# A change to a kernel

A Trainium2 kernel in raw Bass. Each change is traced through the code before it is run; then its result is given, and at the end why.

## The inputs

From the reference program:

~~~python
D_MODEL = 1024
BATCH = 1
SEQ = 512
DEPTH = 1
DEC_BATCH = 8
DEC_SEQ = 8
PAST_LEN = 2048
PAGE_SIZE = 128
SSM_WIDTH = D_MODEL // 2
SSM_GROUP = 16
SSM_GROUPS = SSM_WIDTH // SSM_GROUP
SSM_STATE = 64
DT_MIN = 0.001
DT_MAX = 0.1
SWA_HEADS = 8
SWA_KV_HEADS = 2
SWA_REP = SWA_HEADS // SWA_KV_HEADS
SWA_HEAD_DIM = 64
SWA_WIDTH = SWA_HEADS * SWA_HEAD_DIM
SWA_KV_WIDTH = SWA_KV_HEADS * SWA_HEAD_DIM
WINDOW = 128
REL_BUCKETS = 32
REL_MAX_DIST = 128
MEM_TOKENS = 256
MEM_HEADS = 4
MEM_HEAD_DIM = 128
MEM_WIDTH = MEM_HEADS * MEM_HEAD_DIM
N_BRANCHES = 3
IN_SPLITS = (SSM_WIDTH, SWA_WIDTH, SWA_KV_WIDTH, SWA_KV_WIDTH, MEM_WIDTH)
IN_COLS = sum(IN_SPLITS) + N_BRANCHES * D_MODEL
N_EXPERT_GROUPS = 4
EXPERTS_PER_GROUP = 8
N_EXPERTS = N_EXPERT_GROUPS * EXPERTS_PER_GROUP
TOP_K_IN_GROUP = 2
D_EXPERT = D_MODEL // 4
EPS = 1e-6
NEG_INF = -1e30
kernel_name = 'hybrid_s5_swa_sink_memx_hmoe_step'
~~~

The reference program's inputs, by name, type and shape:

~~~text
x_prompt: float32 [1, 512, 1024]
x_sample: float32 [8, 8, 1024]
cache_swa_k: float32 [1, 8, 128, 2, 64]
cache_swa_v: float32 [1, 8, 128, 2, 64]
state_ssm_re: float32 [1, 8, 32, 64]
state_ssm_im: float32 [1, 8, 32, 64]
cache_mem_k: float32 [1, 8, 256, 4, 128]
cache_mem_v: float32 [1, 8, 256, 4, 128]
mem_prompt: float32 [1, 256, 1024]
norm1_g: float32 [1, 1024]
w_in: float32 [1, 1024, 4864]
lam_re: float32 [1, 32, 64]
lam_im: float32 [1, 32, 64]
log_dt: float32 [1, 32]
bm_re: float32 [1, 32, 64, 16]
bm_im: float32 [1, 32, 64, 16]
cm_re: float32 [1, 32, 16, 64]
cm_im: float32 [1, 32, 16, 64]
d_skip: float32 [1, 512]
w_glu: float32 [1, 512, 512]
b_glu: float32 [1, 512]
sinks: float32 [1, 8]
rel_table: float32 [32, 8]
mem_norm_g: float32 [1, 1024]
w_mem_kv: float32 [1, 1024, 1024]
w_br_ssm: float32 [1, 512, 1024]
w_br_swa: float32 [1, 512, 1024]
w_br_mem: float32 [1, 512, 1024]
w_out: float32 [1, 1024, 1024]
norm2_g: float32 [1, 1024]
w_rg: float32 [1, 1024, 4]
b_rg: float32 [1, 4]
w_rexp: float32 [1, 1024, 32]
b_rexp: float32 [1, 32]
w_e_gate: float32 [1, 32, 1024, 256]
w_e_up: float32 [1, 32, 1024, 256]
w_e_down: float32 [1, 32, 256, 1024]
final_norm_g: float32 [1024]
~~~

## The kernel

This version passes the check below. Parts that the changes do not touch are left out, as marked.

~~~python
from contextlib import ExitStack
# ... lines 2 to 7 stand in the diff
ACT = mybir.ActivationFunctionType
AX = mybir.AxisListType.X
P = 128
D = 1024
KT = D // P
NP_, NB, NQ = 512, 8, 8
T = NP_ + NB * NQ
TT = 5
ROWS = [128, 128, 128, 128, 64]
TH = T // 2
G, CH, ST = 32, 16, 64
L = 8
NC = T // L
# ... lines 21 to 31 left out
WB = 2048
NBLOCKS = 34
RING = 4
# ... lines 35 to 37 left out
O_W = 0
O_X = 8192
O_TH = 12800
O_Z = 17408
O_O = 19712
O_H = O_Z
O_Q = 24320
O_UG = 26624
O_KT = 28928
O_KV = 29504
O_RS, O_EPS, O_KTS = 30784, 30800, 30816
O_ID = 31360
O_ONE = 31488
O_SM = 31616
# ... lines 52 to 58 stand in the diff
S_A8 = 640
S_SC = 768
S_ST = 896
A_VT, A_Y, A_UC, A_TAIL = O_A, O_A + 4096, O_A + 8704, O_A + 12800
A_US = A_TAIL
A_KS = A_TAIL + 2560
A_S = A_TAIL
SLOTS = PC + NB + 1 + NB
A_ZERO = A_TAIL + 5184
A_UP = A_TAIL
A_XR = [O_A + 1024 * t for t in range(4)] + [O_A + 8704]
O_XG, O_DG = O_O, O_UG
A_MK, A_MV = O_A, O_A + 2048
A_MKV, A_KMT, A_SB, A_SKT = O_A + 4096, O_A + 6144, O_A + 7168, O_A + 7444
A_SC, A_PT, A_BI, A_SV, A_SVN = O_A + 8532, O_A + 10580, O_A + 12628, O_A + 14676, O_A + 15700
A_QZ, A_QS, A_SEL = O_A + 16724, O_A + 17748, O_A + 18004
# ... lines 75 to 80 stand in the diff
M_R = O_TH + 2416
M_XG, M_XGT = 22528, 24576
M_THE, M_HID, M_HT, M_YO = 26624, 27136, 27648, 28160
M_IDX = 30208
# ... lines 85 to 94 stand in the diff
        for i in range(first, end + 1):
            chunks += [("gu", i, h, x) for h in range(2) for x in range(2)] if i < end else []
            chunks += [("d", i - 1, 0, x) for x in range(2)] if i > first else []
    return chunks
CHUNKS = plan_chunks()
CHUNK_AT = {name: n for n, name in enumerate(CHUNKS)}
N_MAIN = 6 * NPAIR
# ... lines 102 to 115 left out
assert 10 * OVER <= 40 * TT
assert _at[0] <= O_Z
def plan_jobs():
# ... lines 119 to 122 left out
    jobs += [f"g{j}" for j in range(EARLY)]
    jobs += [f"Z{i}" for i in range(4)] + [f"mm{i}" for i in range(4)] + ["kmT"]
# ... lines 125 to 134 left out
    for t in range(TT - 1):
        jobs += [f"w0{t}"] + ([f"rk{t - 2}"] if t >= 2 else []) + [f"w1{t}"]
        jobs += ([f"x2T{t - 1}"] if t >= 1 else []) + ([f"tb{t - 2}"] if t >= 2 else [])
        jobs += [f"w2{t}"] + ([f"lg{t - 1}"] if t >= 1 else []) + [f"w3{t}"]
    jobs += ["w04", "rk2", "x2T3", "tb2", "w24", "lg3", "x2T4", "lg4", "rk3", "tb3", "rk4", "tb4", "cnt"]
    return {j: i for i, j in enumerate(jobs)}
EARLY = 4
# ... lines 142 to 148 stand in the diff
    return PIECES[first:first + FILL[step]] if step < len(FILL) else PIECES[first:]
def piece_block(piece):
# ... lines 151 to 156 stand in the diff
SAMPLE = [n for n, unit in enumerate(UNITS) if unit[0] in ("ws", "ms")]
SWA = [n for n, unit in enumerate(UNITS) if unit[0] in ("w", "ws")]
J = plan_jobs()
def build(nc, small, ssm, h0, xT, x, memT, mem, wstream, wexp, bias, sbias, skT, sv, mkT, mv, cache_k, cache_v,
          const, rows, wr, out_y, out_kvp, out_mem, out_sk, out_sv, out_ssm):
    u_d = nc.dram_tensor("u_rows", [T, 512], F32)
    k_d = nc.dram_tensor("k_pad", [G, CH, 240], F32)
    kvs_d = nc.dram_tensor("kv_sample", [64, 256], F32)
    x2_d = nc.dram_tensor("xn2_rows", [T, D], F32)
    y_d = nc.dram_tensor("expert_rows", [PAIRS, D], F32)
    def regions(name, dtype):
        tensors = []
        with ExitStack() as stack:
# ... lines 170 to 188 stand in the diff
        ps_ready = sem("ps_ready")
        ps_free = [sem(f"ps_free{i}") for i in range(4)]
        vec_step, act_step = sem("vec_step"), sem("act_step")
        w_ready = [sem(f"w_ready{i}") for i in range(RING)]
# ... lines 193 to 199 stand in the diff
        rs_ready, diag_ready = sem("rs_ready"), sem("diag_ready")
        u_sb, kv_sb, kT_sb, kts_sb, q_sb = (sem(n) for n in ("u_sb", "kv_sb", "kT_sb", "kts_sb", "q_sb"))
        u_out, kvs_out, kz_out = sem("u_out"), sem("kvs_out"), sem("kz_out")
        exp_ssm, trig, ang_ready, par_ready = sem("exp_ssm"), sem("trig"), sem("ang_ready"), sem("par_ready")
        zero_set, y_built, vt_built = sem("zero_set"), sem("y_built"), sem("vt_built")
        ks_sb, vt_sb, ug_sb = sem("ks_sb"), sem("vt_sb"), sem("ug_sb")
        scan, scanned = sem("scan"), sem("scanned")
        yc_sb, gelu_in, gelu_th, zc_ready, z_sb = sem("yc_sb"), sem("gelu_in"), sem("gelu_th"), sem("zc_ready"), sem("z_sb")
        qm_sb, memn, memsq, mkv_sb, kmT_sb, thg_sb, zz_ready = (sem(n) for n in (
            "qm_sb", "memn", "memsq", "mkv_sb", "kmT_sb", "thg_sb", "zz_ready"))
        qz_ready, sel_ready = sem("qz_ready"), sem("sel_ready")
        stat_ready, exp_ready, p_ready, pt_ready, o_sb = (sem(n) for n in (
            "stat_ready", "exp_ready", "p_ready", "pt_ready", "o_sb"))
        ld_kv = [sem(f"ld_kv{i}") for i in range(4)]
        gate_sb, gate_used, h_ready = sem("gate_sb"), sem("gate_used"), sem("h_ready")
        ss2, rt_ready, x2_ready, x2T_sb, gate_d, gate_e, m_onehot, oh_ready, idx_ready = (
# ... lines 216 to 221 stand in the diff
        x2_out = [sem(f"x2_out{i}") for i in range(2)]
        ew_ready = [sem(f"ew_ready{i}") for i in range(NSLOT)]
        ew_used = sem("ew_used")
        xg_ready = [sem(f"xg_ready{i}") for i in range(2)]
        y_sent = [sem(f"y_sent{i}") for i in range(2)]
        xt_ps, xT_sb, gu_ps, th_ready, hid_ready, hT_ps, hT_sb, y_ps, y_copied = (
            sem(n) for n in ("xt_ps", "xT_sb", "gu_ps", "th_ready", "hid_ready", "hT_ps", "hT_sb", "y_ps", "y_copied"))
        ssf, rootf, y_sum, y_done, y_st = (sem(n) for n in ("ssf", "rootf", "y_sum", "y_done", "y_st"))
        out_st = sem("out_st")
        block = ctx.enter_context(nc.Block())
        def pair(job):
            return J[job] % 4
        def filled(eng, job):
            eng.wait_ge(ps_ready, J[job] + 1)
# ... lines 236 to 240 left out
        def gate_slot(j):
            return O_UG + j * T if j < EARLY else O_PW + (j % 3) * T
# ... lines 243 to 257 left out
        @block.sync
        def _(sp):
            sp.dma_start(at(O_SM, (1, N_SMALL)), small).then_inc(ld["small"], 16)
            for s in range(RING):
                sp.dma_start(at(O_W + s * WB, (1, WB)), wstream[s]).then_inc(w_ready[s], 16)
                if s == 0:
                    sp.wait_ge(ld_xT[3], 16)
                if s == 1:
                    for t in range(TT):
                        R = ROWS[t]
                        sp.dma_start(at(A_XR[t], (1, D), pn=R), x[t * 128:t * 128 + R, :]).then_inc(ld_row[t], 16)
                    sp.dma_start(at(A_XR[4], (1, D), p0=64, pn=64), x[512:576, :]).then_inc(ld_row[4], 16)
            with sp.Fori(1, NBLOCKS // RING) as r:
                for s in range(RING):
                    sp.wait_ge(w_used, r * RING + (s + 1 - RING))
                    sp.dma_start(at(O_W + s * WB, (1, WB)), wstream[r * RING + s]).then_inc(w_ready[s], 16)
            for b in range(NBLOCKS // RING * RING, NBLOCKS):
                sp.wait_ge(w_used, b + 1 - RING)
                sp.dma_start(at(O_W + (b % RING) * WB, (1, WB)), wstream[b]).then_inc(w_ready[b % RING], 16)
            def chunk(n, e):
                kind, i, h, x = CHUNKS[n]
                o = 4096 if kind == "d" else 2048 * h
                sp.dma_start(at(SLOTS_E[n % NSLOT], (1, 2048)), wexp[e, :, o:o + 2048]).then_inc(ew_ready[n % NSLOT], 16)
            filled(sp, f"O{len(UNITS) - 1}")
# ... lines 282 to 287 stand in the diff
            for n in range(10, 14):
                sp.wait_ge(w_used, NBLOCKS - 13 + n)
                chunk(n, 2 * CHUNKS[n][1] + CHUNKS[n][3])
            filled(sp, f"lg{TT - 1}")
            sp.wait_ge(x2_out[0], 48)
            sp.wait_ge(x2_out[1], 32)
            for n in range(14, N_MAIN):
                wait_pos(sp, ew_used, n + 1 - NSLOT)
                chunk(n, 2 * CHUNKS[n][1] + CHUNKS[n][3])
            with sp.If(overflow(sp) > 0):
                for n in range(N_MAIN, len(CHUNKS)):
                    j = 2 * (CHUNKS[n][1] - NPAIR) + CHUNKS[n][3]
                    e = sp.value_load(at(M_IDX + 256 + j, (1, 1), pn=1).bitcast(I32), min_val=0, max_val=NE - 1)
                    sp.wait_ge(ew_used, n + 1 - NSLOT)
                    chunk(n, e)
                for s in range(2):
                    sp.wait_ge(y_sent[s], 16 * (NPAIR_ALL // 2))
            for s in range(2):
                sp.wait_ge(y_sent[s], 16 * (NPAIR // 2))
            sp.dma_start(at(M_GF, (1, D)), bass.AP(rows.tensor, rows.offset + D, [[0, P], [1, D]])).then_inc(ld["gf"], 16)
            for t in range(TT):
                R = ROWS[t]
                for k in range(2):
                    sp.dma_start(at(A_WG + t * 2048 + k * D, (1, D), pn=R),
                                 y_d[k * T + t * 128:k * T + t * 128 + R, :]).then_inc(ld_row[t], 16)
            for t in range(TT):
                R = ROWS[t]
                sp.wait_ge(y_done, t + 1)
                sp.dma_start(out_y[t * 128:t * 128 + R, :], at(O_H + t * D, (1, D), pn=R)).then_inc(y_st, 16)
            sp.wait_ge(y_st, 16 * TT)
        @block.tensor
        def _(pe):
            blocks_taken = [0]
            def take(job):
                if J[job] >= 4:
                    pe.wait_ge(ps_free[pair(job)], J[job] // 4)
            def weights():
                b = blocks_taken[0]
                blocks_taken[0] += 1
                pe.wait_ge(w_ready[b % RING], 16 * (b // RING + 1))
                return O_W + (b % RING) * WB
            owed = []
            def signed(ins):
                if owed:
                    ins.then_inc(*owed.pop(0))
# ... lines 333 to 338 stand in the diff
                take(job)
                p = pair(job)
                for half in range(2):
                    for kt in range(kts):
                        if job == "q0" and half == 0:
                            pe.wait_ge(xn_ready, kt + 1)
                        last = mm(pat(p, half * 512, (1, TH)), at(w + kt * wstep, (1, 128)),
                                  at(src + kt * T + half * TH, (1, TH)), start=(kt == 0), stop=(kt == kts - 1))
                return last
            def rows_of(job, off, w, wn, n, src, t, kts=KT, wstep=None, srcw=T):
                wstep = wn if wstep is None else wstep
                R = ROWS[t]
                for kt in range(kts):
                    if job == "u0" and off == 0:
                        pe.wait_ge(gx_ready, kt + 1)
                    last = mm(pat(pair(job), off, (1, n), pn=R), at(src + kt * srcw + t * 128, (1, R)),
                              at(w + kt * wstep, (1, n)), start=(kt == 0), stop=(kt == kts - 1))
                return last
            def side_by_side(job, src, ws):
                for kt in range(KT):
                    for i, (w, n) in enumerate(ws):
                        last = mm(pat(pair(job), 0, (1, n), p0=64 * i, pn=64), at(src + kt * T + 512, (1, 64)),
                                  at(w + kt * 256, (1, n)), start=(kt == 0), stop=(kt == KT - 1))
# ... lines 362 to 370 left out
            for t in range(2, TT - 1):
                take(f"u{t}")
# ... lines 373 to 375 left out
            take("u4")
# ... lines 377 to 379 left out
            take("rsb")
            for t in range(TT):
                R = ROWS[t]
                last = mm(pat(pair("rsb"), t * 128, (1, R)), at(O_ONE, (1, 128), pn=R), at(O_DG + t * 128, (1, R), pn=R),
# ... lines 384 to 386 left out
            for t in range(TT - 1):
                take(f"kv{t}")
                rows_of(f"kv{t}", 0, w, 256, 256, O_XG, t).then_inc(ps_ready, 1)
            take("kv4")
# ... lines 391 to 394 left out
            take("kT")
# ... lines 396 to 399 left out
            for m in range(4):
                if m % 2 == 0:
                    w = weights()
                columns(f"q{m}", w + (m % 2) * 128, 256, O_X, KT).then_inc(ps_ready, 1)
# ... lines 404 to 406 left out
            for i in range(8):
                take(f"K{i}")
                for n in range(4):
                    g = 4 * i + n
                    last = mm(pat(pair(f"K{i}"), n * 128, (1, 128), pn=CH), at(O_TH + 2048 + g * CH, (1, CH)),
# ... lines 412 to 414 left out
            for i in range(4):
                take(f"VT{i}")
                for n in range(8):
                    last = turn_tile(pat(pair(f"VT{i}"), n * 128, (1, 128)),
                                               at(O_O + (8 * i + n) * 128, (1, 128)), ident)
                last.then_inc(ps_ready, 1)
            for i in range(4):
                pe.wait_ge(up_sb, i + 1)
                take(f"U{i}")
# ... lines 424 to 437 left out
            for d in range(8):
                if d % 2 == 0:
                    w = weights()
                columns(f"g0{d}", w + (d % 2) * 128, 256, O_X, KT).then_inc(ps_ready, 1)
                if d % 2:
                    owed.append((w_used, 1))
            for m in range(4):
                if m % 2 == 0:
                    w = weights()
                columns(f"qm{m}", w + (m % 2) * 128, 256, O_X, KT).then_inc(ps_ready, 1)
# ... lines 448 to 451 left out
            for i in range(4):
                take(f"Y{i}")
                for n in range(8):
                    g = 8 * i + n
                    dst = pat(pair(f"Y{i}"), n * 128, (1, 128), pn=NC)
# ... lines 457 to 459 left out
            for j in range(EARLY):
                if j % 2 == 0:
                    w = weights()
                columns(f"g{j}", w + (j % 2) * 128, 256, O_X, KT).then_inc(ps_ready, 1)
# ... lines 464 to 489 left out
            for m in range(4):
                columns(f"G{m}", w + m * 128, 512, O_Z, 4).then_inc(ps_ready, 1)
            owed.append((w_used, 1))
            def scores(n):
# ... lines 494 to 516 left out
                else:
                    pe.wait_ge(qz_ready, 2)
                    for b4 in range(4):
                        pe.wait_ge(ld_kv[b4], 16 * (2 * a + 1))
                    for h in range(MH):
                        for b4 in range(4):
                            last = mm(pat(p, 0, (1, MEM), p0=32 * b4, pn=32), at(A_QZ + (4 * a + b4) * 128 + h * 32, (1, 32)),
                                      at(A_MK + b4 * 1024 + h * MEM, (1, MEM)), start=(h == 0), stop=(h == MH - 1))
                last.then_inc(ps_ready, 1)
            def turn(n):
                kind, a, b = UNITS[n]
                pe.wait_ge(p_ready, n + 1)
                take(f"T{n}")
# ... lines 530 to 536 left out
                elif kind == "ws":
# ... lines 538 to 545 left out
            def outputs(n):
                kind, a, b = UNITS[n]
                pe.wait_ge(pt_ready, n + 1)
                take(f"O{n}")
                p = pair(f"O{n}")
                pt = A_PT + (n % 2) * 1024
                if kind == "w":
                    kbs = 2 if a else 1
                    for kb in range(kbs):
                        for side in range(2):
                            last = mm(pat(p, 0, (1, 256), p0=64 * side, pn=64),
                                      at(O_KV + (a - (kbs - 1) + kb) * 256 + 128 + 64 * b, (1, 64)),
                                      at(pt + kb * 512 + side * 256, (1, 256)), start=(kb == 0), stop=(kb == kbs - 1))
                elif kind == "m":
                    for h in range(MH):
                        for kb in range(2):
                            last = mm(pat(p, h * 128, (1, 128)), at(A_MKV + kb * 1024 + 512 + h * 128, (1, 128)),
                                      at(pt + kb * 512 + h * 128, (1, 128)), start=(kb == 0), stop=(kb == 1))
                elif kind == "ws":
                    pe.wait_ge(ld["svn"], 16)
                    pe.wait_ge(svn_ready, 16)
                    for kv in range(2):
                        for hf in range(2):
                            for b4 in range(4):
                                bb, row = 4 * hf + b4, (kv * 2 + hf) * 128 + b4 * 32
                                dst = pat(p, hf * 128 + kv * 64, (1, 64), p0=32 * b4, pn=32)
                                mm(dst, at(pt + row, (1, 32)), at(A_SV + bb * 128 + kv * 64, (1, 64)), start=True, stop=False)
                            for b4 in range(4):
                                bb, row = 4 * hf + b4, (kv * 2 + hf) * 128 + b4 * 32
                                dst = pat(p, hf * 128 + kv * 64, (1, 64), p0=32 * b4, pn=32)
                                last = mm(dst, at(pt + 512 + row, (1, 32), pn=8),
                                          at(A_SVN + bb * 128 + kv * 64, (1, 64), pn=8), start=False, stop=True)
                else:
                    for b4 in range(4):
                        pe.wait_ge(ld_kv[b4], 16 * (2 * a + 2))
                    for kb in range(2):
                        for b4 in range(4):
                            last = mm(pat(p, 0, (1, 512), p0=32 * b4, pn=32), at(pt + kb * 128 + b4 * 32, (1, 32)),
                                      at(A_MK + b4 * 1024 + kb * 512, (1, 512)), start=(kb == 0), stop=(kb == 1))
                last.then_inc(ps_ready, 1)
            def rotate(n):
                pe.wait_ge(sel_ready, SAMPLE.index(n) + 1)
                take(f"R{n}")
# ... lines 589 to 594 left out
            pe.wait_ge(qm_sb, 4)
            pe.wait_ge(kmT_sb, 1)
            pe.wait_ge(mkv_sb, 4)
            n_units = len(UNITS)
            held, pieces_left = {}, list(PIECES)
            def piece(name):
                kind, n, blk = name[0], int(name[1:].rstrip("ab")), piece_block(name)
# ... lines 602 to 622 stand in the diff
                for b in list(held):
                    if any(piece_block(q) == b for q in pieces_left):
                        break
                    del held[b]
                    done += 1
                if done:
                    owed.append((w_used, done))
            scores(0)
            for n in range(n_units + 1):
                if n + 1 < n_units:
# ... lines 633 to 637 left out
                for q in pieces_at(n):
                    piece(q)
                if n < n_units:
                    turn(n)
            for q in pieces_at(n_units + 1):
                piece(q)
            pe.wait_ge(gate_used, 16)
            def turn_norm(t):
                R = ROWS[t]
                pe.wait_ge(h_ready, 4 * (t + 1))
                take(f"x2T{t}")
                for kt in range(KT):
                    last = turn_tile(pat(pair(f"x2T{t}"), kt * 128, (1, R)),
                                     at(O_H + t * D + kt * 128, (1, 128), pn=R), at(O_ID, (1, R), pn=R))
                last.then_inc(ps_ready, 1)
            def logits(t):
# ... lines 654 to 657 left out
                take(f"lg{t}")
                for kt in range(KT):
                    last = mm(pat(pair(f"lg{t}"), 0, (1, 40), pn=R), at(M_X2T + (t % 2) * 1024 + kt * 128, (1, R)),
                              at(M_WR + kt * 40, (1, 40)), start=(kt == 0), stop=(kt == KT - 1))
                last.then_inc(ps_ready, 1)
            def ranks(t):
                R = ROWS[t]
                pe.wait_ge(m_onehot, t + 1)
                take(f"rk{t}")
                dst = pat(pair(f"rk{t}"), 0, (1, 32), pn=R)
                last = mm(dst, at(R_TRI, (1, R), pn=R), at(R_M + t * 32, (1, 32), pn=R), start=True, stop=(t == 0))
                if t:
                    last = mm(dst, at(O_ONE, (1, R)), at(R_MC + (t - 1) * 32, (1, 32)), start=False, stop=True)
                last.then_inc(ps_ready, 1)
            def table(t):
                R = ROWS[t]
                pe.wait_ge(oh_ready, t + 1)
                take(f"tb{t}")
                for x in range(2):
                    for k in range(2):
                        last = mm(pat(pair(f"tb{t}"), 0, (1, 2 * NPAIR), p0=RB * x, pn=RB),
# ... lines 679 to 683 left out
            for t in range(TT - 1):
                for b in range(4):
                    if t == 0:
                        w_out[b] = weights()
                    take(f"w{b}{t}")
# ... lines 689 to 697 left out
            for b in (0, 2):
                take(f"w{b}4")
# ... lines 700 to 788 left out
        def _(act):
            c = Chain(act, act_step)
            fn = nc.scalar.activation
            for i in range(4):
                act.dma_start(at(O_XG + i * 2 * T, (1, 2 * T)), xT[:, i * 2 * T:(i + 1) * 2 * T]).then_inc(ld_xT[i], 16)
            act.dma_start(at(O_TH, (1, 2048)), ssm).then_inc(ld["ssm"], 16)
            act.dma_start(at(O_ID, (1, 128)), const[:, 0:128]).then_inc(ld["const"], 16)
            act.wait_ge(ld["small"], 16)
            fn(at(O_SM + S_T, (1, 32)), at(O_SM + S_LD, (1, 32)), ACT.Exp).then_inc(exp_ssm, 1)
            act.wait_ge(ang_ready, 1)
            fn(at(O_SM + S_T + 32, (1, 32)), at(O_SM + S_T + 64, (1, 32)), ACT.Exp).then_inc(exp_ssm, 1)
            fn(at(O_SM + S_T + 96, (1, 64)), at(O_SM + S_T + 160, (1, 64)), ACT.Sin).then_inc(trig, 1)
            act.wait_ge(ones_set, 2)
            for t in range(TT):
# ... lines 803 to 805 left out
                fn(at(A_Y, (1, D)), at(A_XR[t], (1, D)), ACT.Square, accum_out=at(O_RS + t, (1, 1))).then_inc(x_sq, 1)
            act.wait_ge(x_sq, TT)
            fn(at(O_RS, (1, TT)), at(O_RS, (1, TT)), ACT.Sqrt, scale=1.0 / D, bias=at(O_EPS, (1, 1))).then_inc(root_ready, 1)
# ... lines 809 to 868 left out
            act.sem_inc(gate_sb, EARLY)
# ... lines 870 to 881 left out
            for t in range(2):
                wait_pos(act, memsq, t)
                fn(at(A_MKV, (1, D)), at(A_MV + t * D, (1, D)), ACT.Square, accum_out=at(O_RS + 8 + t, (1, 1))).then_inc(memsq, 1)
            act.wait_ge(memsq, 2)
            fn(at(O_RS + 8, (1, 2)), at(O_RS + 8, (1, 2)), ACT.Sqrt, scale=1.0 / D, bias=at(O_EPS, (1, 1))).then_inc(root_ready, 1)
            act.wait_ge(rs_ready, 2)
            for i in range(4):
                filled(act, f"mm{i}")
                c.do(fn(at(A_MKV + i * 256, (1, 256)), pat(pair(f"mm{i}"), 0, (1, 256)), ACT.Copy, scale=at(O_RS + 8, (1, 1))))
                copy_out(f"mm{i}", at(A_MKV + 1024 + i * 256, (1, 256)), pat(pair(f"mm{i}"), 512, (1, 256)), mkv_sb,
# ... lines 892 to 894 left out
            for m in range(4):
                filled(act, f"G{m}")
                c.free(fn(at(A_THG + m * T, (TH, 2), (1, TH)), pat(pair(f"G{m}"), 0, (512, 2), (1, TH)), ACT.Tanh, scale=0.5,
                          bias=at(O_SM + S_BG + m, (1, 1))), f"G{m}")
            act.wait_ge(*c.last)
            act.sem_inc(thg_sb, 1)
            def stat(n, k):
                return O_SM + S_ST + (n % 2) * 28 + 4 * k
            def exponentials(n):
# ... lines 904 to 908 left out
                if kind in ("w", "ws"):
                    keys = 136 if kind == "ws" else (256 if a else 128)
                    for m in range(4):
                        fn(at(sc + m * 256, (1, keys)), at(sc + m * 256, (1, keys)), ACT.Exp,
                           bias=at(stat(n, 1) + m, (1, 1)), accum_out=at(stat(n, 3) + m, (1, 1)))
                    fn(at(stat(n, 4), (1, 4)), at(stat(n, 2), (1, 4)), ACT.Exp).then_inc(exp_ready, 1)
                else:
                    for m in range(4 if kind == "m" else 1):
                        ins = fn(at(sc + m * 256, (1, 256)), pat(pair(f"S{n}"), m * 256, (1, 256)), ACT.Exp, scale=MEM_SCALE,
# ... lines 918 to 921 left out
            def turned(n):
# ... lines 923 to 927 left out
                if kind == "ws":
                    c.do(fn(at(pt, (1, 512)), pat(p, 0, (1, 512)), ACT.Copy))
                    ins = fn(at(pt + 512, (1, 512), pn=8), pat(p, 512, (1, 512), pn=8), ACT.Copy)
                else:
                    w = 256 if kind == "ms" else (512 if kind == "w" and a == 0 else 1024)
                    ins = fn(at(pt, (1, w)), pat(p, 0, (1, w)), ACT.Copy)
# ... lines 934 to 936 left out
            def output(n):
# ... lines 938 to 940 left out
                if kind == "w":
                    ins = fn(at(O_O + 2 * b * T + a * 128, (T, 2), (1, 128)), pat(p, 0, (128, 2), (1, 128)), ACT.Copy)
                elif kind == "m":
                    ins = fn(at(O_O + 2304 + a * 128, (T, 4), (1, 128)), pat(p, 0, (128, 4), (1, 128)), ACT.Copy)
                c.free(ins, f"O{n}")
                act.wait_ge(*c.last)
                act.sem_inc(o_sb, 1)
            def rotated(n):
                kind, a, b = UNITS[n]
                if kind == "ms":
                    copy_out(f"R{n}", at(O_O + 2304 + 512 + a * 32, (NQ, 4), (T, 4), (1, NQ)),
                             pat(pair(f"R{n}"), 0, (32, 4), (8, 4), (1, NQ)), o_sb)
                    return
                filled(act, f"R{n}")
                for kv in range(2):
                    for side in range(2):
                        ins = fn(at(O_O + 2 * kv * T + 512, (NQ, NB), (T, 2), (1, NQ), p0=64 * side, pn=64),
                                 pat(pair(f"R{n}"), 8 * side, (32, NB), (16, 2), (1, NQ), p0=64 * kv, pn=64), ACT.Copy)
# ... lines 959 to 962 left out
                act.sem_inc(o_sb, 1)
            def gate_half(name):
                j, half = int(name[1:-1]), "ab".index(name[-1])
                filled(act, name)
                if j >= EARLY + 3:
                    act.wait_ge(gate_used, j - 2)
                c.free(fn(at(gate_slot(j) + half * TH, (1, TH)), pat(pair(name), 0, (1, TH)), ACT.Tanh, scale=0.5), name)
# ... lines 970 to 975 stand in the diff
                if n + 1 < n_units:
                    exponentials(n + 1)
                if n - 2 in SAMPLE:
# ... lines 979 to 987 stand in the diff
                R = ROWS[t]
                if t >= 2:
                    filled(act, f"lg{t - 2}")
                copy_out(f"x2T{t}", at(M_X2T + (t % 2) * 1024, (128, KT), (1, R)),
                         pat(pair(f"x2T{t}"), 0, (128, KT), (1, R)), x2T_sb)
            def shift(b):
                filled(act, f"w{b}4")
                fn(at(M_THE + b * 128, (1, 256), pn=64), pat(pair(f"w{b}4"), 0, (1, 256), p0=64, pn=64), ACT.Copy)\
                    .then_inc(side_ready, 1)
            for t in range(TT):
# ... lines 998 to 1007 left out
                fn(at(M_JUNK, (1, D), pn=R), at(O_H + t * D, (1, D), pn=R), ACT.Square, accum_out=ss).then_inc(ss2, 1)
                act.wait_ge(ss2, t + 1)
                fn(ss, ss, ACT.Sqrt, scale=1.0 / D, bias=at(O_EPS, (1, 1), pn=R)).then_inc(rt_ready, 1)
# ... lines 1011 to 1013 left out
            fn(last, last, ACT.Copy, scale=at(R_SS + 4, (1, 1), pn=ROWS[4])).then_inc(x2_ready, 1)
            act.wait_ge(gate_d, 1)
            fn(at(R_GE, (1, 20)), at(R_GE, (1, 20)), ACT.Exp).then_inc(gate_e, 1)
            fn(at(R_ED, (1, 5)), at(R_ED, (1, 5)), ACT.Exp).then_inc(gate_e, 1)
            def rows_turned(i):
                act.wait_ge(xt_ps, i + 1)
                wait_pos(act, gu_ps, i - 1)
                fn(at(M_XGT + (i % 2) * 1024, (1, 1024)), pat(0, 0, (1, 1024)), ACT.Copy).then_inc(xT_sb, 1)
            def hidden_turned(i):
                act.wait_ge(hT_ps, i + 1)
                wait_pos(act, y_ps, i - 1)
                fn(at(M_HT + (i % 2) * 256, (1, 256)), pat(2, 0, (1, 256)), ACT.Copy).then_inc(hT_sb, 1)
            def gate(i):
                act.wait_ge(gu_ps, i + 1)
                wait_pos(act, hid_ready, i - 1)
                fn(at(M_THE + (i % 2) * 256, (1, 256)), pat(1, (i % 2) * 512, (1, 256)), ACT.Tanh, scale=0.5)\
# ... lines 1030 to 1042 left out
            fn(at(R_SS + 15, (1, 1)), at(O_EPS, (1, 1)), ACT.Sqrt)
            for t in range(TT):
# ... lines 1045 to 1047 left out
                fn(at(M_JUNK, (1, D), pn=R), at(O_H + t * D, (1, D), pn=R), ACT.Square, accum_out=ss).then_inc(ssf, 1)
                act.wait_ge(ssf, t + 1)
                fn(ss, ss, ACT.Sqrt, scale=1.0 / D, bias=at(O_EPS, (1, 1), pn=R)).then_inc(rootf, 1)
        @block.vector
        def _(dve):
            c = Chain(dve, vec_step)
            v = nc.vector
            def sm(k, n=32, p0=0, pn=P):
                return at(O_SM + S_T + 32 * k, (1, n), p0=p0, pn=pn)
# ... lines 1057 to 1066 left out
            for kt in range(KT):
                if kt % 2 == 0:
                    dve.wait_ge(ld_xT[kt // 2], 16)
                c.do(v.tensor_scalar(at(O_XG + kt * T, (1, T)), at(O_XG + kt * T, (1, T)), at(O_SM + S_G1 + kt, (1, 1)), None,
                                     ALU.mult), gx_ready)
            op(v.tensor_scalar(at(O_SM + S_BG, (1, 4)), at(O_SM + S_BG, (1, 4)), 0.5, None, ALU.mult))
# ... lines 1073 to 1157 left out
            for hf in range(2):
                dims = ((144, 16), (CH, 9), (1, CH))
                g0 = 16 * hf
                dst = at(A_Y + g0 * 144, *dims)
# ... lines 1162 to 1234 left out
            def advance(src, dst, k):
                v.tensor_tensor(at(t1, (64, 2), (32, 2), (1, G)), at(O_SM + S_A8, (64, 2), (32, 2), (1, G)),
                                at(A_S + src, (0, 2), (CS, 2), (1, G)), ALU.mult).then_inc(scan, 1)
# ... lines 1238 to 1249 left out
            for n in range(NB):
                src, dst = (64 + n) * G, (73 + n) * G
# ... lines 1252 to 1270 left out
            dve.wait_ge(out_st, 16 * 2)
# ... lines 1272 to 1287 left out
            def maxima(n):
# ... lines 1289 to 1293 left out
                if kind in ("w", "ws"):
# ... lines 1295 to 1302 left out
                    else:
                        keys = 136
                        sc_v = at(sc, (256, 4), (1, keys))
                        sink = at(O_SM + S_SS, (1, 2), (0, 2))
# ... lines 1307 to 1318 left out
                    c.do(v.tensor_tensor(stat(n, 2), sink, stat(n, 0), ALU.subtract), stat_ready)
# ... lines 1320 to 1323 left out
            def divide(n):
                kind, a, b = UNITS[n]
                if kind in ("w", "ws"):
                    dve.wait_ge(exp_ready, SWA.index(n) + 1)
# ... lines 1328 to 1335 left out
                elif kind == "ms":
                    op(v.reciprocal(stat(n, 5, 1), stat(n, 3, 1)))
                    c.do(v.tensor_scalar(stat(n, 6), at(A_SB + 272, (1, 4)), stat(n, 5, 1), None, ALU.mult), p_ready)
                else:
                    keys = 256 if kind == "m" or a else 128
                    op(v.reciprocal(stat(n, 5), stat(n, 3)))
                    c.do(v.tensor_tensor(at(sc, (256, 4), (1, keys)), at(sc, (256, 4), (1, keys)),
                                         at(O_SM + S_ST + (n % 2) * 28 + 20, (1, 4), (0, keys)), ALU.mult), p_ready)
            def select(n):
                k, job, base = SAMPLE.index(n), f"O{n}", O_SM + S_ST + (n % 2) * 28
# ... lines 1346 to 1364 left out
            for kv in range(2):
                for side in range(2):
                    op(v.tensor_copy(at(A_QS + 8 * side, (32, NB), (16, 2), (1, NQ), p0=64 * kv, pn=64),
                                     at(O_Q + 2 * kv * T + 512, (NQ, NB), (T, 2), (1, NQ), p0=64 * side, pn=64)), False)
# ... lines 1369 to 1371 left out
            def piece(name):
# ... lines 1373 to 1375 left out
                m0 = at(O_TH + d * T, (1, T))
                gate = O_TH + d * T if kind == "c" else gate_slot(n)
                if kind == "p":
                    dve.wait_ge(gate_sb, n + 1)
                g2 = at(gate, (TH, 2), (1, TH))
                c.free(v.scalar_tensor_tensor(g2, g2, 1.0, pat(pair(name), 0, (512, 2), (1, TH)), ALU.add, ALU.mult), name)
                if kind == "p":
                    c.settle()
                    if n < 8:
# ... lines 1385 to 1390 stand in the diff
                if n + 1 < n_units:
                    maxima(n + 1)
                if n < n_units:
# ... lines 1394 to 1408 stand in the diff
                c.settle()
                dve.sem_inc(h_ready, 1)
            def add_sides(b):
# ... lines 1412 to 1418 stand in the diff
                c.free(v.scalar_tensor_tensor(h[1], at(M_THE + b * 128, (1, 256), pn=64), 0.5, h[1], ALU.mult, ALU.add), job)
                c.settle()
                dve.sem_inc(h_ready, 2)
            def inverse_norm(t):
                ss = at(R_SS + t, (1, 1), pn=ROWS[t])
                dve.wait_ge(rt_ready, t + 1)
                c.do(v.reciprocal(ss, ss), rs_last if t == TT - 1 else None)
                c.settle()
            def norm(t):
                if t == 0:
# ... lines 1429 to 1431 left out
                    c.do(v.tensor_tensor(at(M_WR, (40, KT), (1, 40)), at(M_WR, (40, KT), (1, 40)), at(M_GT, (1, KT), (0, 40)),
# ... lines 1433 to 1436 left out
                c.do(v.scalar_tensor_tensor(at(M_X2 + (t % 2) * 1024, (1, D)), at(O_H + t * D, (1, D)), at(R_SS + t, (1, 1)),
# ... lines 1438 to 1477 left out
            def add_table(t):
# ... lines 1479 to 1482 left out
                elif t < TT - 1:
# ... lines 1484 to 1488 left out
            def numbers(src, col, n):
                f, z = at(src, (1, n)), at(R_TB + 32, (1, n))
# ... lines 1491 to 1585 left out
            def combine(t):
                R = ROWS[t]
                h = at(O_H + t * D, (1, D), pn=R)
# ... lines 1589 to 1592 left out
            def finish(t):
                R = ROWS[t]
                h = at(O_H + t * D, (1, D), pn=R)
# ... lines 1596 to 1606 left out
        @block.gpsimd
        def _(pool):
            stores = [0]
            def store(dst, src):
                pool.dma_start(dst, src).then_inc(out_st, 16)
# ... lines 1612 to 1631 left out
            for s in range(L):
                pool.dma_start(at(A_VT, (128, G), (1, 128), p0=CH * s, pn=CH),
# ... lines 1634 to 1638 left out
            pool.dma_start(at(A_MK, (1, KT * MEM)), memT).then_inc(ld["memT"], 16)
# ... lines 1640 to 1656 left out
            pool.wait_ge(mkv_sb, 4)
            store(out_mem.rearrange("(t p) f -> p t f", p=128), at(A_MKV, (1024, 2), (1, 1024)))
            for a in range(2):
                for part, src in enumerate((mkT, mv)):
                    if part or a:
                        filled(pool, f"{'S' if part else 'O'}{UNITS.index(('ms', a if part else a - 1, 0))}")
                    for b4 in range(4):
# ... lines 1664 to 1671 stand in the diff
            pool.dma_start(at(R_TRI, (1, N_CONST - 128)), const[:, 128:N_CONST]).then_inc(ld["rows"], 16)
            for t in range(TT):
                R = ROWS[t]
                if t == TT - 1:
                    filled(pool, f"w2{t}")
                    nc.gpsimd.memset(at(M_XG, (1, 2048)), 0.0).then_inc(xg_clear, 1)
                if t == TT - 1:
# ... lines 1679 to 1681 left out
                    nc.gpsimd.tensor_tensor(at(M_X2, (1, D), pn=R), at(O_H + t * D, (1, D), pn=R), at(M_G2, (1, D), pn=R),
# ... lines 1683 to 1716 left out
            pool.wait_ge(out_st, 16 * stores[0])
# ... lines 1718 to 1720 left out
def kernel(**inputs):
# ... lines 1722 to 1730 left out
    small = cat([
        dup(a["lam_re"][0]), dup(a["lam_im"][0]), tile(a["log_dt"][0], (P, 1)),
        a["norm1_g"][0].reshape(KT, P).T, a["mem_norm_g"][0].reshape(KT, P).T, a["b_glu"][0].reshape(4, P).T,
# ... lines 1734 to 1741 left out
    xT = x.reshape(T, KT, P).transpose(2, 1, 0).reshape(P, -1)
    memT = a["mem_prompt"][0].reshape(MEM, KT, P).transpose(2, 1, 0).reshape(P, -1)
    w_in, w_kv = a["w_in"][0], a["w_mem_kv"][0]
    at = np.cumsum([0, 512, 512, 256, 512])
# ... lines 1746 to 1753 left out
    blocks += gate_blocks[:EARLY // 2]
# ... lines 1755 to 1759 left out
    for kind, i in BRANCH_BLOCKS:
# ... lines 1761 to 1810 left out
~~~

## The check

Each version is built for the chip and then run in the instruction-level simulator with its race detector on. The run must end, and the outputs must be finite and agree with the reference within bounds. A version can fail by a data race, a semaphore race, a deadlock, NaN or inf, wrong values, a read of memory that it has not written, or a refusal by the build. The simulator fills memory that was never written with NaN and refuses most reads of bytes that still belong to an earlier tile. The race detector takes semaphore waits and drains, with what follows from them, as order. Queue order serves between TensorE's matmuls and transposes, except in the row-tile case below; on another engine it does not order a compute instruction's write after an earlier compute instruction's read, whatever the distance. It also counts as data races, when nothing orders them, two engines on one PSUM bank and 32-partition quadrant, reads included; two matmuls from different row tiles of one tiling mode into one bank and quadrant; and two Pool instructions in which different Q7 cores both read or both write the same 16 partitions, the cores being counted from each operand's start partition. A wait on an engine's compute instruction covers its earlier compute instructions. Most reads of SBUF or PSUM bytes last written under another tensor's name are refused, padding included.

## Change 1, to the kernel above

~~~diff
--- before.py
+++ after.py
@@ -2,6 +2,7 @@
 import concourse.bass as bass
 from concourse import mybir
 F32 = mybir.dt.float32
+F32R = mybir.dt.float32r
 U32 = mybir.dt.uint32
 I32 = mybir.dt.int32
 ALU = mybir.AluOpType
@@ -52,7 +53,7 @@
 O_PW = 32640
 O_A = 34368
 WORDS = 53136
-REGIONS = [(0, O_TH), (O_TH, O_A), (O_A, WORDS)]
+REGIONS = [(0, O_TH), (O_TH, O_Z), (O_Z, O_A), (O_A, WORDS)]
 S_LR, S_LI, S_LD, S_G1, S_GM, S_BG, S_DS, S_SK, S_SS = 0, 32, 64, 96, 104, 112, 116, 148, 156
 N_SMALL = 158
 S_T = 160
@@ -75,6 +76,10 @@
 A_THG = O_A + 8704
 O_QM = O_O + 2304
 A_WG = O_A
+A_XH, A_OSH, A_OMH = O_A + 12628, O_Z, O_A + 10324
+HI_AT = {("p", 0): O_A, ("p", 1): O_A + 2048, ("g", 3): O_UG, ("g", 4): O_A, ("g", 5): O_UG,
+         ("p", 2): O_A + 4096, ("g", 6): O_A, ("g", 7): O_A + 2048, ("p", 3): O_A + 6144}
+SPLITS = ["os", ("p", 0), "x0", "x1", ("p", 1), ("g", 3), ("g", 4), ("g", 5), "om", ("p", 2), ("g", 6), ("g", 7), ("p", 3)]
 M_X2 = O_X
 M_X2T = O_X + 2048
 M_G2, M_WR, M_BR, M_GT = O_TH, O_TH + 2048, O_TH + 2368, O_TH + 2408
@@ -85,10 +90,10 @@
 M_JUNK = O_KT
 M_GF = M_XG
 A_GL = A_TAIL
-SLOTS_E = [O_A + 2048 * j for j in range(9)] + [O_SM] + [O_W + 2048 * j for j in (2, 3, 0, 1)]
+SLOTS_E = [O_A + 2048 * j for j in (4, 2, 0, 1, 7, 8, 3, 5, 6)] + [O_SM] + [O_W + 2048 * j for j in (2, 3, 0, 1)]
 SLOTS_E += [O_X, O_X + 2048, O_TH]
 NSLOT = len(SLOTS_E)
-assert SLOTS_E[8] + 2048 <= WORDS and O_X + 4096 <= O_TH
+assert max(SLOTS_E[:9]) + 2048 <= WORDS and O_X + 4096 <= O_TH
 def plan_chunks():
     chunks = []
     for first, end in ((0, NPAIR), (NPAIR, NPAIR_ALL)):
@@ -142,7 +147,8 @@
 PIECES = [f"c{d}" for d in range(8)] + [f"g{j}{h}" for j in range(EARLY, EARLY + 3) for h in "ab"]
 PIECES += [f"p{j}" for j in range(EARLY)]
 for _j in range(EARLY, 16):
-    PIECES += [f"p{_j}"] + ([f"g{_j + 3}a", f"g{_j + 3}b"] if _j + 3 < 16 else [])
+    PIECES += [f"p{_j}"] + (["p5"] if _j == 4 else []) + ([f"g{_j + 3}a", f"g{_j + 3}b"] if _j + 3 < 16 else [])
+PIECES.pop(len(PIECES) - 1 - PIECES[::-1].index("p5"))
 FILL = [1, 1, 1, 1, 1, 1, 1, 1, 1, 1, 2, 2, 4, 4, 4, 4]
 def pieces_at(step):
     first = sum(FILL[:step])
@@ -151,6 +157,12 @@
     kind, n = piece[0], int(piece[1:].rstrip("ab"))
     return kind, n // (2 if kind == "g" else 4)
 BRANCH_BLOCKS = list(dict.fromkeys(piece_block(q) for q in PIECES))
+def block_index(block):
+    return NBLOCKS - 4 - len(BRANCH_BLOCKS) + BRANCH_BLOCKS.index(block)
+def last_piece(block):
+    return [q for q in PIECES if piece_block(q) == block][-1]
+def is_late(piece):
+    return piece[0] == "p" or (piece[0] == "g" and int(piece[1:-1]) >= EARLY + 3)
 UNITS = [("w", qt, kv) for qt in range(2) for kv in range(2)] + [("ms", 0, 0)]
 UNITS += [("w", qt, kv) for qt in range(2, 4) for kv in range(2)] + [("ws", 0, 0), ("ms", 1, 0)]
 UNITS += [("m", qt, 0) for qt in range(4)]
@@ -170,19 +182,21 @@
             for i, (start, end) in enumerate(REGIONS):
                 tensors.append(stack.enter_context(nc.sbuf_tensor(f"{name}{i}", [P, end - start], dtype)))
         return tensors
-    sb = regions("sb", F32)
+    sb, sr = regions("sb", F32), regions("sr", F32R)
     with ExitStack() as ctx:
         def sem(name):
             return ctx.enter_context(nc.semaphore(name))
         ps = [ctx.enter_context(nc.psum_tensor(f"ps{i}", [P, 1024], F32)) for i in range(4)]
         def view(tensors, off, dims, p0=0, pn=P):
-            i = next(i for i, (_, end) in enumerate(REGIONS) if off < end) if isinstance(off, int) else 2
+            i = next(i for i, (_, end) in enumerate(REGIONS) if off < end) if isinstance(off, int) else 3
             start, end = REGIONS[i]
             if isinstance(off, int):
                 assert off + sum(s * (n - 1) for s, n in dims if s > 0) < end
             return bass.AP(tensors[i], (off - start) + p0 * (end - start), [[end - start, pn]] + [[s, n] for s, n in dims])
         def at(off, *dims, p0=0, pn=P):
             return view(sb, off, dims, p0, pn)
+        def r32(off, n):
+            return view(sr, off, ((1, n),))
         def pat(i, off, *dims, p0=0, pn=P):
             return bass.AP(ps[i], p0 * 1024 + off, [[1024, pn]] + [[s, n] for s, n in dims])
         ident = at(O_ID, (1, 128))
@@ -193,7 +207,7 @@
         w_used = sem("w_used")
         ld = {n: sem("ld_" + n) for n in ("small", "ssm", "const", "h0", "memT", "mem", "bias", "samp", "svn", "uc", "T",
                                           "rows", "wr", "gf")}
-        ld_x = [sem(f"ld_x{t}") for t in range(TT)]
+        ld_x4 = sem("ld_x4")
         ld_xT = [sem(f"ld_xT{i}") for i in range(4)]
         ld_row = [sem(f"ld_row{t}") for t in range(TT)]
         x_sq, ones_set, gx_ready, xn_ready = sem("x_sq"), sem("ones_set"), sem("gx_ready"), sem("xn_ready")
@@ -216,6 +230,7 @@
             sem(n) for n in ("ss2", "rt_ready", "x2_ready", "x2T_sb", "gate_d", "gate_e", "m_onehot", "oh_ready", "idx_ready"))
         oh2_ready, tb2_ps, over_step, side_ready, wr_ready, rs_last, x2_gain = (
             sem(n) for n in ("oh2_ready", "tb2_ps", "over_step", "side_ready", "wr_ready", "rs_last", "x2_gain"))
+        hi_ready, lo_ready = sem("hi_ready"), sem("lo_ready")
         xg_clear = sem("xg_clear")
         t_ready, svn_ready, up_sb, root_ready = sem("t_ready"), sem("svn_ready"), sem("up_sb"), sem("root_ready")
         k_out = [sem(f"k_out{i}") for i in range(4)]
@@ -282,6 +297,10 @@
             sp.wait_ge(out_st, 16 * 7)
             sp.wait_ge(o_sb, len(UNITS))
             for n in range(9):
+                if n == 1:
+                    filled(sp, "g15b")
+                if n == 6:
+                    filled(sp, "p15")
                 chunk(n, 2 * CHUNKS[n][1] + CHUNKS[n][3])
             sp.wait_ge(gate_used, 16)
             chunk(9, 2 * CHUNKS[9][1] + CHUNKS[9][3])
@@ -333,6 +352,10 @@
                 return ins
             def mm(*a, **kw):
                 return signed(nc.tensor.matmul(*a, **kw))
+            def three(out, w_hi, w_lo, x_hi, x_lo, start, stop):
+                mm(out, r32(w_hi, 128), r32(x_hi, TH), start=start, stop=False)
+                mm(out, r32(w_hi, 128), r32(x_lo, TH), start=False, stop=False)
+                return mm(out, r32(w_lo, 128), r32(x_hi, TH), start=False, stop=stop)
             def turn_tile(*a):
                 return signed(nc.tensor.transpose(*a))
             def columns(job, w, wstep, src, kts):
@@ -602,21 +625,36 @@
                 if blk not in held:
                     held[blk] = weights()
                 w = held[blk]
+                if is_late(name):
+                    pe.wait_ge(lo_ready, SPLITS.index(blk) + 1)
+                    wh = HI_AT[blk]
                 if kind == "g":
                     half = "ab".index(name[-1])
+                    if name == "g7a":
+                        pe.wait_ge(lo_ready, SPLITS.index("x1") + 1)
                     take(name)
                     for kt in range(KT):
-                        last = mm(pat(pair(name), 0, (1, TH)), at(w + (n % 2) * 128 + kt * 256, (1, 128)),
-                                  at(O_X + kt * T + half * TH, (1, TH)), start=(kt == 0), stop=(kt == KT - 1))
-                else:
-                    src = {"c": O_Z, "p": O_O + n // 8 * 2304}[kind]
+                        wo, xo = (n % 2) * 128 + kt * 256, kt * T + half * TH
+                        if is_late(name):
+                            last = three(pat(pair(name), 0, (1, TH)), wh + wo, w + wo, A_XH + xo, O_X + xo, kt == 0, kt == KT - 1)
+                        else:
+                            last = mm(pat(pair(name), 0, (1, TH)), at(w + wo, (1, 128)), at(O_X + xo, (1, TH)),
+                                      start=(kt == 0), stop=(kt == KT - 1))
+                elif kind == "c":
                     if name == "c0":
                         pe.wait_ge(zz_ready, 1)
+                    last = columns(name, w + (n % 4) * 512, 128, O_Z, 4)
+                else:
                     if name == "p0":
-                        pe.wait_ge(o_sb, 10)
+                        pe.wait_ge(lo_ready, SPLITS.index("os") + 1)
                     if name == "p8":
-                        pe.wait_ge(o_sb, n_units)
-                    last = columns(name, w + (n % 4) * 512, 128, src, 4)
+                        pe.wait_ge(lo_ready, SPLITS.index("om") + 1)
+                    take(name)
+                    for half in range(2):
+                        for kt in range(4):
+                            wo, xo = (n % 4) * 512 + kt * 128, kt * T + half * TH
+                            last = three(pat(pair(name), half * 512, (1, TH)), wh + wo, w + wo,
+                                         (A_OSH if n < 8 else A_OMH) + xo, O_O + n // 8 * 2304 + xo, kt == 0, kt == 3)
                 last.then_inc(ps_ready, 1)
                 pieces_left.pop(0)
                 done = 0
@@ -970,6 +1008,12 @@
                 if half:
                     act.wait_ge(*c.last)
                     act.sem_inc(gate_sb, 1)
+            def high_weights(block):
+                b = block_index(block)
+                act.wait_ge(w_ready[b % RING], 16 * (b // RING + 1))
+                fn(r32(HI_AT[block], 2048), at(O_W + (b % RING) * WB, (1, WB)), ACT.Copy).then_inc(hi_ready, 1)
+            def high(dst, src, n):
+                fn(r32(dst, n), at(src, (1, n)), ACT.Copy).then_inc(hi_ready, 1)
             n_units = len(UNITS)
             exponentials(0)
             for n in range(n_units + 2):
@@ -979,9 +1023,39 @@
                     rotated(n - 2)
                 if 1 <= n <= n_units and n - 1 not in SAMPLE:
                     output(n - 1)
+                if n == 11:
+                    act.wait_ge(o_sb, 10)
+                    filled(act, "O10")
+                    high(A_OSH, O_O, 2304)
+                    high_weights(("p", 0))
+                if n == 12:
+                    high(A_XH, O_X, 2304)
+                    high(A_XH + 2304, O_X + 2304, 2304)
+                    high_weights(("p", 1))
+                if n == 13:
+                    act.wait_ge(gate_used, 4)
+                    high_weights(("g", 3))
+                    filled(act, last_piece(("p", 0)))
+                    high_weights(("g", 4))
+                if n == 15:
+                    act.wait_ge(o_sb, n_units)
+                    high(A_OMH, O_O + 2304, 2304)
+                    act.wait_ge(out_st, 16 * 7)
+                    high_weights(("p", 2))
                 for q in pieces_at(n):
                     if q[0] == "g":
                         gate_half(q)
+                    if q == "g8b":
+                        filled(act, last_piece(("g", 3)))
+                        high_weights(("g", 5))
+                    if q == "g10b":
+                        filled(act, last_piece(("g", 4)))
+                        high_weights(("g", 6))
+                    if q == "g11b":
+                        filled(act, last_piece(("p", 1)))
+                        high_weights(("g", 7))
+                    if q == "g12b":
+                        high_weights(("p", 3))
                 if n < n_units:
                     turned(n)
             def copy_x2T(t):
@@ -1385,6 +1459,12 @@
                         c.do(v.scalar_tensor_tensor(m0, m0, 0.5, at(gate, (1, T)), ALU.mult, ALU.add), gate_used)
                     else:
                         c.do(v.tensor_tensor(at(O_Q + d * T, (1, T)), m0, at(gate, (1, T)), ALU.add), gate_used)
+            def low(what, src, hi, n):
+                k = SPLITS.index(what) + 1
+                dve.wait_ge(hi_ready, k)
+                v.tensor_tensor(r32(src, n), at(src, (1, n)), r32(hi, n).bitcast(F32), ALU.subtract).then_inc(lo_ready, 1)
+            def low_weights(block):
+                low(block, O_W + (block_index(block) % RING) * WB, HI_AT[block], WB)
             n_units = len(UNITS)
             maxima(0)
             for n in range(n_units + 2):
@@ -1394,15 +1474,40 @@
                     divide(n)
                 if n - 1 in SAMPLE:
                     select(n - 1)
+                if n == 11:
+                    low("os", O_O, A_OSH, 2304)
+                    low_weights(("p", 0))
+                if n == 15:
+                    low("om", O_O + 2304, A_OMH, 2304)
+                    low_weights(("p", 2))
                 for q in pieces_at(n):
                     if q[0] != "g":
                         piece(q)
+                    if q == "p0":
+                        filled(dve, "g6b")
+                        low("x0", O_X, A_XH, 2304)
+                    if q == "p1":
+                        low("x1", O_X + 2304, A_XH + 2304, 2304)
+                    if q == "p2":
+                        low_weights(("p", 1))
+                    if q == "p4":
+                        low_weights(("g", 3))
+                    if q == "p5":
+                        low_weights(("g", 4))
+                    if q == "p6":
+                        low_weights(("g", 5))
+                    if q == "p8":
+                        low_weights(("g", 6))
+                    if q == "p9":
+                        low_weights(("g", 7))
+                    if q == "p10":
+                        low_weights(("p", 3))
             c.settle()
             n5 = TT
             def add_h(b, t):
                 R, job = ROWS[t], f"w{b}{t}"
                 if b == 0:
-                    dve.wait_ge(ld_x[t], 16)
+                    dve.wait_ge(ld_kv[t], 16 * 5)
                 filled(dve, job)
                 h = at(O_H + t * D + b * 256, (1, 256), pn=R)
                 c.free(v.scalar_tensor_tensor(h, pat(pair(job), 0, (1, 256), pn=R), 0.5, h, ALU.mult, ALU.add), job)
@@ -1412,7 +1517,7 @@
                 job = f"w{b}4"
                 h = [at(O_H + 4 * D + (b + i) * 256, (1, 256), pn=64) for i in range(2)]
                 if b == 0:
-                    dve.wait_ge(ld_x[4], 16)
+                    dve.wait_ge(ld_x4, 16)
                 filled(dve, job)
                 op(v.scalar_tensor_tensor(h[0], pat(pair(job), 0, (1, 256), pn=64), 0.5, h[0], ALU.mult, ALU.add), False)
                 dve.wait_ge(side_ready, b // 2 + 1)
@@ -1664,8 +1769,9 @@
                         pool.dma_start(at(A_MK + b4 * 1024, (1, 1024)), src[4 * a + b4]).then_inc(ld_kv[b4], 16)
             for t in range(TT):
                 R = ROWS[t]
-                filled(pool, ("c7", "c7", "p7", "p7", "p15")[t])
-                pool.dma_start(at(O_H + t * D, (1, D), pn=R), x[t * 128:t * 128 + R, :]).then_inc(ld_x[t], 16)
+                filled(pool, ("p7", "p7", "p7", "p7", "p15")[t])
+                pool.dma_start(at(O_H + t * D, (1, D), pn=R), x[t * 128:t * 128 + R, :])\
+                    .then_inc(ld_kv[t] if t < TT - 1 else ld_x4, 16)
             pool.wait_ge(gate_used, 16)
             pool.dma_start(at(M_G2, (1, D)), bass.AP(rows.tensor, rows.offset, [[0, P], [1, D]])).then_inc(ld["rows"], 16)
             pool.dma_start(at(M_WR, (1, 368)), wr).then_inc(ld["wr"], 16)
~~~

### Trace

1. Hunks in order.
- `F32R` is defined. `REGIONS` is split at `O_Z`, giving four tensors per name.
- New addresses: `A_XH`, `A_OSH`, `A_OMH`, `HI_AT`, and the list `SPLITS`.
- `SLOTS_E[:9]` is permuted to 4, 2, 0, 1, 7, 8, 3, 5, 6.
- `p5` moves ahead of `g7a`. `block_index`, `last_piece` and `is_late` are added.
- `sr` tensors and `r32` are added, and the dynamic view index goes from 2 to 3.
- `ld_x` becomes `ld_x4` plus reuse of `ld_kv`. `hi_ready` and `lo_ready` are new.
- SP waits for `g15b` and `p15` between chunks.
- PE late pieces run three F32R matmuls each. ACT writes the highs, DVE writes the lows in place.
- Pool's h loads wait for `p7` or `p15`.

2. Piece list. After the pop the late order is p4 p5 g7a g7b g8a g8b p6 g9a g9b p7 g10a g10b p8 g11a g11b p9 and so on. `FILL` sums to 30 through step 15. Step 11 is g6a g6b, step 12 is p0 to p3, step 13 is p4 p5 g7a g7b, step 14 is g8a g8b p6 g9a, step 15 is g9b p7 g10a g10b, and step 16 takes the other 18 of 48. First appearances of blocks keep their order: c0 c1 g2 g3 p0 p1 g4 g5 p2 g6 g7 p3, twelve blocks. `block_index` therefore starts at 34-4-12 = 18: g3=21, p0=22, p1=23, g4=24, g5=25, p2=26, g6=27, g7=28, p3=29. PE reaches them through `weights()` in that same order.

3. Do the counters match `SPLITS`? ACT issues os, p0 (n=11); x0, x1, p1 (12); g3, g4 (13); g5 after g8b (14); om, p2, then g6 after g10b (15); g7 after g11b, p3 after g12b (16). DVE issues os, p0 (11); x0, x1, p1 (12); g3, g4 (13); g5 (14); om, p2 (15); g6, g7, p3 (16). Both equal `SPLITS`. Each counter has one incrementing engine, and ScalarE and VectorE queues are strict FIFO in the Trainium skill's PSUM page, so a count k means splits 1 to k.

4. Deadlock through the weight ring? Block b is loaded at `w_used >= b-3`.
- g4 (24) needs 21, met once g2 ends at g5b.
- g5 (25) needs 22, block g3, which ends at g7b. The owed count rides on the first transpose of turn(13), whose `p_ready` comes from divide(13), before DVE's pieces of n=13. At g7b p0 is released too, giving 23.
- p2 (26) needs 23: present. g6 (27) needs 24 and g7 (28) needs 25: both come after p7, when p1 and g4 leave `held` together, carried by g10a, which needs only lo g5 (n=14).
- p3 (29) needs 26, block g5, ending at g11b and carried by p9, which needs only lo p2.
No load waits on the split it feeds.

5. Cycles between ACT, DVE and PE. g7a needs lo g3, issued by DVE after p4; p4 needs lo p1, issued after p2. ACT's `gate_used >= 4` at n=13 needs p0 to p3 on DVE, whose inputs are the n=11 and n=12 highs. Gate j=7 needs gate_used 5 (p4), j=8 needs 6 (p5), and `p5` comes before g8 in the list. PSUM pairs: T12 takes p0's pair, S14 p1's, g7a takes S14's (freed by exponentials(14) before ACT's n=13 highs). At n=15 the PE takes of g9b and p7 free from p6 and g9a, both handled at n=14. At step 16, p8 waits om and p2, issued at n=15 behind waits for o_sb 15 and out_st 112; o_sb reaches 15 with `output(14)`. The chain always advances.

6. High buffers over live data?
- p0 and p1 highs cover `A_MK`, 4096 words; `filled(act, "O10")` stands first, and ms1 is the last reader.
- `A_OSH` covers `O_Z`; the c pieces ended at step 7 on PE, before O10.
- `A_XH` is 12628 to 17236, over `A_BI`, `A_SV`, `A_SVN` and the head of `A_QZ`. Their last users are units 8, 9 and 10, also before O10; `A_QS` starts at 17748 and `A_SEL` at 18004. A store sourced from there would be in lines left out.
- `A_OMH` is 10324 to 12628, over the end of `A_SC` and all `A_PT`; written after o_sb 15.
- p2 covers `A_MKV`, guarded by o_sb and by out_st 112 for the store. p3 is 6144 to 8192 over `A_KMT`, `A_SB`, `A_SKT`, unused after O14.
- g3 and g5 share `O_UG`: gate_used 4 frees the early gates, `last_piece(("g", 3))` frees g3. g4 follows p3, g6 follows g9b, g7 follows p7.

7. In-place lows against earlier readers. `O_X` is rewritten after `filled(dve, "g6b")`, the last full-precision reader; g7a waits x1. Slot g3 still serves g6, and its low follows DVE's p4, later on PE than g6b. A refill of a slot follows `w_used`, which follows the matmul, the low and the high, so the DMA is ordered behind ACT's and DVE's accesses too.

8. Names and bytes. The highs and lows are written through `r32` under `sr`; PE reads `sr`, and `low` reads the high as `r32(hi, n).bitcast(F32)`, still `sr`. `low` reads `src` under `sb`, last written there by DMA, ACT or the xn step. Afterwards `O_X`, `O_UG`, `O_W`, `O_H` and `O_A` are written under `sb` (norm, shift, DMA) before their printed reads. One question is h tile 4, loaded on 64 rows only: its readers use `pn=R`. The region split does not cross a printed view, since `O_TH + 4608 = O_Z`, and `view` asserts it.

9. Expert chunks. Chunk 0 goes to 8192 to 10240 after o_sb 15: p3's high ends at 8192 and `A_OMH` begins at 10324. Chunks 1 to 5 (4096, 0, 2048, 14336, 16384) follow g15b, past p11, g13, g15 and the last `A_XH` read there. Chunks 6 to 8 (6144, 10240, 12288) follow p15. The only tail of `A_XH` in 12288 to 14336 is also covered.

10. The h loads. Tiles 0 to 3 cover 17408 to 21504, that is `A_OSH` and part of the first `O_O` half, both last read by p7; tile 4 reaches 22528 and waits p15. `ld_kv[t]` takes four cache loads (64), then the h load, so 80 means all five; PE's greatest wait, 64, precedes p7 on its own queue, so the fifth increment cannot fill it.

11. Operands. The F32R matmuls have 128 columns by 288 moving, inside one bank, `start` only at kt 0 and one group per half. ACT Copy and DVE subtract round into F32R outputs; the dropped low-by-low product is tiny. `low` has equal input and output patterns, and tensor_tensor has no 2-port mode, so in-place is sound. Both inputs start at partition 0.

12. Weighing. No fault was found. The riskiest new access is the in-place low over `O_X` and the ring slots, closed by `filled(dve, "g6b")` and `pe.wait_ge(lo_ready, SPLITS.index(blk) + 1)`. Residual doubt lies in lines left out (the sources of stores, the F32R rules of the builder). The forecast is a pass.

Verdict before the run: it passes the check (chance of passing: 80 in 100).

### Result

The version passed the check. It also gave the right result on a Trainium2 chip.

## Why change 1 passed

A near version deadlocked:

~~~text
DeadlockException: Deadlock detected!
simulate(): machine quiescent with 7 timeline(s) still parked — deadlock:
  Core 0: ACT waits for an instruction of its own.
  The program has branches, so an instruction said to be still to come may never run.
  Core 0: ACT is stuck at I-5742 (EventSemaphore, just before kernel.py:1016): o_sb (Sem180) is 10 and must be >= 11. ACT I-5766 (EventSemaphore, just before kernel.py:982) would add 1, but comes 15 instructions after this wait, on the same engine; 4 more instructions would add to it.
[cut]
~~~

From that version to this one:

~~~diff
--- before.py
+++ after.py
@@ -1025,5 +1025,5 @@
                     output(n - 1)
                 if n == 11:
-                    act.wait_ge(o_sb, 11)
+                    act.wait_ge(o_sb, 10)
                     filled(act, "O10")
                     high(A_OSH, O_O, 2304)
@@ -1463,5 +1463,5 @@
                 k = SPLITS.index(what) + 1
                 dve.wait_ge(hi_ready, k)
-                v.tensor_tensor(r32(src, n), at(src, (1, n)), at(hi, (1, n)), ALU.subtract).then_inc(lo_ready, 1)
+                v.tensor_tensor(r32(src, n), at(src, (1, n)), r32(hi, n).bitcast(F32), ALU.subtract).then_inc(lo_ready, 1)
             def low_weights(block):
                 low(block, O_W + (block_index(block) % RING) * WB, HI_AT[block], WB)
~~~

The easiest place to break was ACT's own wait on `o_sb`, which ACT also increments. SAMPLE is units 4, 9 and 10. When ACT reaches `if n == 11:`, it has run `output` for units 0 to 3 and 5 to 8, which is 8 increments, plus `rotated(4)` and `rotated(9)`: 10 in all.

`act.wait_ge(o_sb, 10)` is therefore met. The eleventh increment is `rotated(10)`, at n = 12, later on the same queue.

The near version waited for 11. Its message says ACT stands at 10, and that I-5766, 15 instructions later on the same engine, would add 1, with 4 more to add to it. Those are likely `rotated(10)` and then `output(11)` to `output(14)`. An engine whose queue is strict FIFO (the PSUM page of the Trainium skill) cannot pass its own wait on a later increment. That rule, and the message, decide the case.

Ten is also enough for the data. `high(A_OSH, O_O, 2304)` reads only the first 2304 words of `O_O`. All nine w and ws units have written there by then. The printed copy of unit 10, whose `a` is 1, starts at `O_O + 2304 + 512 + 32`, outside that range.

The near version's other differing line concerns names: `low` now reads the high copy through `r32`, the name under which ACT wrote it. No run isolates that line.

The trace in hindsight. The forecast was right, but no step counted the line that the near version broke: step 5 says "The chain always advances" without testing `act.wait_ge(o_sb, 10)` at n = 11. It checks only 15, at n = 15. Steps 3, 4 and 5 otherwise carry the pass, and step 8 rightly found the `bitcast` line.

Step 9 is false in "The only tail of `A_XH` in 12288 to 14336": that range holds its start, 12628 to 14336; the tail, 16384 to 17236, lies in chunk 5's slot, after `g15b`. Step 1's "three F32R matmuls each" is loose: `three` is called once per K-tile, so a late piece runs 24.

The PSUM pairs in step 5 rest on job lines left out. The passing run settles the doubts on the builder's F32R rules and the stores for this version in the simulator; the correct chip run settles the result there.

To carry over. When a new wait is placed inside a loop on the engine that also increments that semaphore, count the increments already issued before that wait, those earlier in the same trip and sample units and their delays included. Check also that this count covers exactly the bytes read next.
